# Order of the attention stages and the interleaved convolution and output-projection work in the unit loop

A Trainium2 kernel in Tile, reviewed for correctness before it was run.

## The reference

~~~python
import math
import jax, jax.numpy as jnp
from jax import lax
import numpy as np
D_MODEL = 1024
BATCH = 1
SEQ = 512
DEPTH = 1
N_META = 16
ATTN_HEADS = 4
ATTN_DK = 64
ATTN_DV = 2 * ATTN_DK
ATTN_WIDTH = ATTN_HEADS * ATTN_DV
CONV_WIDTH = D_MODEL - ATTN_WIDTH
CONV_K = 3
MIX_WIDTH = ATTN_WIDTH + CONV_WIDTH
Q_COLS = ATTN_HEADS * 2 * ATTN_DK
K_COLS = Q_COLS
V_COLS = ATTN_WIDTH
IN_COLS = Q_COLS + K_COLS + V_COLS + 3 * CONV_WIDTH
Q_BLOCK = 128
REL_BUCKETS = 32
REL_MAX_DIST = 128
PEER_HEADS = 8
PEER_NKEYS = 128
PEER_N = PEER_NKEYS * PEER_NKEYS
PEER_DQ = 256
PEER_TOPK = 16
PEER_CHUNK = 256
DEEPNORM_ALPHA = (2 * DEPTH) ** 0.25
DEEPNORM_BETA = (8 * DEPTH) ** -0.25
LN_EPS = 1e-5
RMS_EPS = 1e-5
NEG_BIG = -1e30
kernel_name = "hymba_diffattn_shortconv_peer_deepnorm"
def layer_norm(x, g, b):
    xf = x.astype(jnp.float32)
    mu = xf.mean(-1, keepdims=True)
    var = jnp.square(xf - mu).mean(-1, keepdims=True)
    return ((xf - mu) * lax.rsqrt(var + LN_EPS) * g.astype(jnp.float32) + b.astype(jnp.float32)).astype(x.dtype)
def t5_bucket(qpos, kpos):
    n = jnp.maximum(qpos[:, None] - kpos[None, :], 0)
    max_exact = REL_BUCKETS // 2
    nf = jnp.maximum(n, 1).astype(jnp.float32)
    large = max_exact + (jnp.log(nf / max_exact) / math.log(REL_MAX_DIST / max_exact)
                         * (REL_BUCKETS - max_exact)).astype(jnp.int32)
    large = jnp.minimum(large, REL_BUCKETS - 1)
    return jnp.where(n < max_exact, n, large)
def diff_attn_block(qb, qpos, k, v, kpos, rel_bias, lam):
    logits = jnp.einsum('bqhmd,bkhmd->bhmqk', qb.astype(jnp.float32), k.astype(jnp.float32)) * (ATTN_DK ** -0.5)
    bias = rel_bias.astype(jnp.float32)[t5_bucket(qpos, kpos)]
    bias = jnp.transpose(bias, (2, 0, 1))[None, :, None]
    mask = kpos[None, :] <= qpos[:, None]
    logits = jnp.where(mask, logits + bias, NEG_BIG)
    p = jax.nn.softmax(logits, axis=-1)
    attn = p[:, :, 0] - lam * p[:, :, 1]
    return jnp.einsum('bhqk,bkhd->bqhd', attn, v.astype(jnp.float32))
def differential_attention(q, k, v, rel_bias, lam, subln_g, lam_init):
    Bn, L = q.shape[0], q.shape[1]
    kpos = jnp.arange(L, dtype=jnp.int32)
    mpos = jnp.arange(N_META, dtype=jnp.int32)
    out_meta = diff_attn_block(q[:, :N_META], mpos, k[:, :N_META], v[:, :N_META], mpos, rel_bias, lam)
    n_blk = (L - N_META) // Q_BLOCK
    q_real = q[:, N_META:].reshape(Bn, n_blk, Q_BLOCK, ATTN_HEADS, 2, ATTN_DK)
    q_real = jnp.moveaxis(q_real, 1, 0)
    def one_block(args):
        qb, bi = args
        qpos = N_META + bi * Q_BLOCK + jnp.arange(Q_BLOCK, dtype=jnp.int32)
        return diff_attn_block(qb, qpos, k, v, kpos, rel_bias, lam)
    out_real = lax.map(one_block, (q_real, jnp.arange(n_blk, dtype=jnp.int32)))
    out_real = jnp.moveaxis(out_real, 0, 1).reshape(Bn, L - N_META, ATTN_HEADS, ATTN_DV)
    out = jnp.concatenate([out_meta, out_real], axis=1)
    out = out * lax.rsqrt(jnp.square(out).mean(-1, keepdims=True) + RMS_EPS)
    out = out * subln_g.astype(jnp.float32) * (1.0 - lam_init)
    return out.reshape(Bn, L, ATTN_WIDTH).astype(q.dtype)
def short_conv(z, w):
    return lax.conv_general_dilated(z, w[:, None, :].astype(z.dtype), window_strides=(1,),
                                    padding=[(CONV_K - 1, 0)],
                                    dimension_numbers=('NWC', 'WIO', 'NWC'),
                                    feature_group_count=CONV_WIDTH)
def peer(x, w_q, sub_keys, u, v):
    Bn, L, _ = x.shape
    T = Bn * L
    n_chunks = -(-T // PEER_CHUNK)
    pad = n_chunks * PEER_CHUNK - T
    xt = jnp.pad(x.reshape(T, D_MODEL), ((0, pad), (0, 0))).reshape(n_chunks, PEER_CHUNK, D_MODEL)
    def one_chunk(xc):
        q = (xc @ w_q).reshape(PEER_CHUNK, PEER_HEADS, 2, PEER_DQ // 2)
        s = jnp.einsum('thpd,hpnd->thpn', q.astype(jnp.float32), sub_keys.astype(jnp.float32))
        s1, i1 = lax.top_k(s[:, :, 0], PEER_TOPK)
        s2, i2 = lax.top_k(s[:, :, 1], PEER_TOPK)
        cand = (s1[..., :, None] + s2[..., None, :]).reshape(PEER_CHUNK, PEER_HEADS, PEER_TOPK * PEER_TOPK)
        sc, ci = lax.top_k(cand, PEER_TOPK)
        idx = (jnp.take_along_axis(i1, ci // PEER_TOPK, axis=-1) * PEER_NKEYS
               + jnp.take_along_axis(i2, ci % PEER_TOPK, axis=-1))
        g = jax.nn.softmax(sc, axis=-1)
        ue = u[idx]
        ve = v[idx]
        act = jax.nn.gelu(jnp.einsum('td,thkd->thk', xc, ue), approximate=False)
        return jnp.einsum('thk,thkd->td', (g * act).astype(xc.dtype), ve)
    out = lax.map(one_chunk, xt)
    return out.reshape(n_chunks * PEER_CHUNK, D_MODEL)[:T].reshape(Bn, L, D_MODEL)
def setup_inputs(seed: int = 0) -> dict:
    key = jax.random.key(seed)
    ks = jax.random.split(key, 24)
    f32 = jnp.float32
    nrm = lambda k, shape, s: jax.random.normal(k, shape, f32) * s
    col_scale = jnp.concatenate([
        jnp.ones((Q_COLS + K_COLS,), f32), jnp.full((V_COLS,), DEEPNORM_BETA, f32),
        jnp.ones((2 * CONV_WIDTH,), f32), jnp.full((CONV_WIDTH,), DEEPNORM_BETA, f32)])
    return {
        "x": nrm(ks[0], (BATCH, SEQ, D_MODEL), 1.0),
        "meta_tokens": nrm(ks[1], (N_META, D_MODEL), 1.0),
        "ln_in_g": 1.0 + nrm(ks[2], (D_MODEL,), 0.02),
        "ln_in_b": nrm(ks[3], (D_MODEL,), 0.02),
        "rel_bias": nrm(ks[4], (REL_BUCKETS, ATTN_HEADS), 0.5),
        "w_in": nrm(ks[5], (DEPTH, D_MODEL, IN_COLS), D_MODEL ** -0.5) * col_scale,
        "conv_w": nrm(ks[6], (DEPTH, CONV_K, CONV_WIDTH), CONV_K ** -0.5),
        "lambda_q1": nrm(ks[7], (DEPTH, ATTN_DK), 0.1),
        "lambda_k1": nrm(ks[8], (DEPTH, ATTN_DK), 0.1),
        "lambda_q2": nrm(ks[9], (DEPTH, ATTN_DK), 0.1),
        "lambda_k2": nrm(ks[10], (DEPTH, ATTN_DK), 0.1),
        "subln_g": 1.0 + nrm(ks[11], (DEPTH, ATTN_DV), 0.02),
        "w_out": nrm(ks[12], (DEPTH, MIX_WIDTH, D_MODEL), MIX_WIDTH ** -0.5) * DEEPNORM_BETA,
        "ln1_g": 1.0 + nrm(ks[13], (DEPTH, D_MODEL), 0.02),
        "ln1_b": nrm(ks[14], (DEPTH, D_MODEL), 0.02),
        "peer_w_q": nrm(ks[15], (DEPTH, D_MODEL, PEER_HEADS * PEER_DQ), D_MODEL ** -0.5),
        "peer_sub_keys": nrm(ks[16], (DEPTH, PEER_HEADS, 2, PEER_NKEYS, PEER_DQ // 2), (PEER_DQ // 2) ** -0.5),
        "peer_u": nrm(ks[17], (DEPTH, PEER_N, D_MODEL), D_MODEL ** -0.5),
        "peer_v": nrm(ks[18], (DEPTH, PEER_N, D_MODEL), DEEPNORM_BETA * PEER_HEADS ** -0.5),
        "ln2_g": 1.0 + nrm(ks[19], (DEPTH, D_MODEL), 0.02),
        "ln2_b": nrm(ks[20], (DEPTH, D_MODEL), 0.02),
    }
def reference(x, meta_tokens, ln_in_g, ln_in_b, rel_bias, w_in, conv_w, lambda_q1, lambda_k1,
              lambda_q2, lambda_k2, subln_g, w_out, ln1_g, ln1_b, peer_w_q, peer_sub_keys,
              peer_u, peer_v, ln2_g, ln2_b):
    Bn = x.shape[0]
    meta = jnp.broadcast_to(meta_tokens[None].astype(x.dtype), (Bn, N_META, D_MODEL))
    h = jnp.concatenate([meta, x], axis=1)
    h = layer_norm(h, ln_in_g, ln_in_b)
    L = h.shape[1]
    splits = [Q_COLS, Q_COLS + K_COLS, Q_COLS + K_COLS + V_COLS,
              Q_COLS + K_COLS + V_COLS + CONV_WIDTH, Q_COLS + K_COLS + V_COLS + 2 * CONV_WIDTH]
    for l in range(DEPTH):
        lam_init = 0.8 - 0.6 * math.exp(-0.3 * l)
        lam = (jnp.exp(jnp.dot(lambda_q1[l].astype(jnp.float32), lambda_k1[l].astype(jnp.float32)))
               - jnp.exp(jnp.dot(lambda_q2[l].astype(jnp.float32), lambda_k2[l].astype(jnp.float32)))
               + lam_init)
        proj = h @ w_in[l]
        q, k, v, gb, gc, z = jnp.split(proj, splits, axis=-1)
        q = q.reshape(Bn, L, ATTN_HEADS, 2, ATTN_DK)
        k = k.reshape(Bn, L, ATTN_HEADS, 2, ATTN_DK)
        v = v.reshape(Bn, L, ATTN_HEADS, ATTN_DV)
        attn_out = differential_attention(q, k, v, rel_bias, lam, subln_g[l], lam_init)
        conv_out = gb * short_conv(gc * z, conv_w[l])
        mix = jnp.concatenate([attn_out, conv_out], axis=-1) @ w_out[l]
        h = layer_norm(DEEPNORM_ALPHA * h + mix, ln1_g[l], ln1_b[l])
        ffn = peer(h, peer_w_q[l], peer_sub_keys[l], peer_u[l], peer_v[l])
        h = layer_norm(DEEPNORM_ALPHA * h + ffn, ln2_g[l], ln2_b[l])
    return h[:, N_META:]
_first_inputs = setup_inputs
def setup_inputs(seed=0):
    import zlib
    import numpy as np
    out = dict(_first_inputs(seed))
    spreads = {}
    factors = {'lambda_q1': 2.936,
     'lambda_k1': 4.178,
     'lambda_q2': 8.0,
     'lambda_k2': 8.0,
     'subln_g': 6.036,
     'ln2_g': 2.834,
     'ln2_b': 2.949}
    for name, (base, spread) in spreads.items():
        noise = np.random.default_rng([zlib.crc32(name.encode()), seed]).standard_normal(out[name].shape)
        drawn = base * np.exp(spread * noise) if base else spread * noise
        out[name] = __import__('jax').numpy.asarray(drawn.astype(out[name].dtype))
    for name, factor in factors.items():
        out[name] = (out[name] * factor).astype(out[name].dtype)
    return out
_narrow_inputs = setup_inputs
def setup_inputs(seed=0):
    out = dict(_narrow_inputs(seed))
    wider = {'lambda_q1': 12.0, 'lambda_k1': 12.0, 'lambda_k2': 3.88, 'ln2_g': 3.18, 'ln2_b': 3.19}
    for name, times in wider.items():
        mean = out[name].mean()
        out[name] = (mean + times * (out[name] - mean)).astype(out[name].dtype)
    return out
_drawn_inputs = setup_inputs
def setup_inputs(seed=0):
    import zlib
    import numpy as np
    out = dict(_drawn_inputs(seed))
    spreads = {}
    factors = {}
    for name, (base, spread) in spreads.items():
        noise = np.random.default_rng([zlib.crc32(name.encode()), seed]).standard_normal(out[name].shape)
        drawn = base * np.exp(spread * noise) if base else spread * noise
        out[name] = __import__('jax').numpy.asarray(drawn.astype(out[name].dtype))
    for name, factor in factors.items():
        out[name] = (out[name] * factor).astype(out[name].dtype)
    return out
~~~

## The kernel before

This version deadlocked:

~~~text
DeadlockException: Deadlock detected!
Tile wh_3407 (needed by I-3411, InstActivation from kernel.py::97) is waiting for a slot of tag 'wh' (without tag= or offset=, a tile's tag is its name) of pool 'wst' (bufs=3); all of that tag's slots are held by wh_2555, wh_2569, wh_3385.
Tile w_3797 (needed by I-3798, InstDMACopy from kernel.py::116) is waiting for a slot of tag 'w' (without tag= or offset=, a tile's tag is its name) of pool 'wst' (bufs=3); all of that tag's slots are held by w_3409, w_3415, w_3791.
Tile xh_2766 (needed by I-2768, InstActivation from kernel.py::104) is waiting for a slot of tag 'ph' of pool 'wk' (bufs=2); all of that tag's slots are held by ph_2551, ph_2720.
If the tiles on a line above must be live at the same time, raise bufs= for their tag or give some of them another tag.
  line 673, in kernel: with tile.TileContext(nc) as tc:
~~~

~~~python
import math
from contextlib import ExitStack
import numpy as np
import concourse.bass as bass
import concourse.tile as tile
from concourse import mybir
import concourse._compat as _compat
def _warn_once_fixed(msg, *args, **kwargs):
    kwargs.pop("level", None)
    pass
_compat.warn_once_per_call_stack = _warn_once_fixed
_compat.log.warn_once_per_call_stack = _warn_once_fixed
try:
    bass.log.warn_once_per_call_stack = _warn_once_fixed
except Exception:
    pass
F32 = mybir.dt.float32
F16 = mybir.dt.float16
I32 = mybir.dt.int32
U32 = mybir.dt.uint32
AF = mybir.ActivationFunctionType
OP = mybir.AluOpType
AX = mybir.AxisListType
P = 128
D = 1024
KT = D // P
NM = 16
T = 512
NT = T // P
L = NM + T
H = 4
DK = 64
PH = 8
NK = 128
K = 16
ALPHA = 2.0 ** 0.25
EPS = 1e-5
NEG = -1e30
LAM0 = 0.8 - 0.6 * math.exp(0.0)
WS = 256.0
GS = 64.0
RW = 655
NB = 32
DT = 3
TD = DT * P
CT = 32
TB = 16
UG = 2
GG = 8
NSP = 40
NR = 16
SIDE = 3.0
def _bcast(ap, n):
    return bass.AP(tensor=ap.tensor, offset=ap.offset, ap=[[0, P], [1, n]])
def build(tc, A, out):
    nc = tc.nc
    V, S, G, PE, SY = nc.vector, nc.scalar, nc.gpsimd, nc.tensor, nc.sync
    PSUM, DRAM = bass.MemoryType.PSUM, bass.MemoryType.DRAM
    st = ExitStack()
    per = st.enter_context(tc.tile_pool(name="per", bufs=1))
    small = st.enter_context(tc.tile_pool(name="small", bufs=4))
    dram = st.enter_context(tc.tile_pool(name="dram", bufs=1, space=DRAM))
    psA = st.enter_context(tc.tile_pool(name="psA", bufs=2, space=PSUM))
    ps_ = st.enter_context(ExitStack())
    psB = ps_.enter_context(tc.tile_pool(name="psB", bufs=6, space=PSUM))
    def bank(dt=F32):
        return psB.tile([P, 512 if dt == F32 else 1024], dt, name="b" if dt == F32 else "bh", tag="b")
    def bankA():
        return psA.tile([P, 512], F32, name="pa")
    x1 = [per.tile([P, D], F32, name=f"x1_{i}") for i in range(NT)]
    tTh = per.tile([P, KT, L], F16, name="tTh")
    tTl = per.tile([P, KT, L], F16, name="tTl")
    ident = per.tile([P, P], F16, name="ident")
    mhalf = per.tile([P, 1], F32, name="mhalf")
    V.memset(mhalf, -0.5)
    def rstd(var, n, eps):
        ve = small.tile([P, 1], F32, name="ve")
        y = small.tile([P, 1], F32, name="ry")
        t = small.tile([P, 1], F32, name="rt")
        V.tensor_scalar(ve[:n], var, eps, None, op0=OP.add)
        G.tensor_tensor(y[:n], ve[:n], mhalf[:n], op=OP.pow)
        V.scalar_tensor_tensor(t[:n], y[:n], y[:n], ve[:n], op0=OP.mult, op1=OP.mult)
        V.tensor_scalar(t[:n], t[:n], -0.5, 1.5, op0=OP.mult, op1=OP.add)
        V.tensor_tensor(y[:n], y[:n], t[:n], op=OP.mult)
        return y
    def layer_norm(x, n, g, b, pool_add):
        stt = small.tile([P, 2, 6], F32, name="bst")
        mv = small.tile([P, 2], F32, name="bmv")
        for c in range(2):
            V.bn_stats(stt[:n, c, :], x[:n, c * 512:(c + 1) * 512])
        V.bn_aggr(mv[:n], stt[:n])
        r = rstd(mv[:n, 1:2], n, EPS)
        V.tensor_scalar(x[:n], x[:n], mv[:n, 0:1], r[:n], op0=OP.subtract, op1=OP.mult)
        V.tensor_tensor(x[:n], x[:n], g[:n], op=OP.mult)
        (G if pool_add else V).tensor_tensor(x[:n], x[:n], b[:n], op=OP.add)
    def split(hi, lo, src, scale):
        S.activation(hi, src, AF.Copy, scale=scale)
        V.scalar_tensor_tensor(lo, src, scale, hi, op0=OP.mult, op1=OP.subtract)
    rw = ExitStack()
    wst = rw.enter_context(tc.tile_pool(name="wst", bufs=3, side="right"))
    def rows_to_T(x, n, c0, pool, lo_eng):
        xh = pool.tile([P, D], F16, name="xh", tag="ph")
        xl = pool.tile([P, D], F16, name="xl", tag="pl")
        S.activation(xh[:n], x[:n], AF.Copy)
        lo_eng.tensor_tensor(xl[:n], x[:n], xh[:n], op=OP.subtract)
        for s, d in ((xh, tTh), (xl, tTl)):
            p = bank(F16).rearrange("p (k t) -> p k t", k=KT)
            for k in range(KT):
                PE.transpose(p[:, k, :n], s[:n, k * P:(k + 1) * P], ident[:n, :n])
            (S.copy if d is tTh else V.tensor_copy)(d[:, :, c0:c0 + n], p[:, :, :n])
    def load_w(src, nb):
        wh = wst.tile([P, KT, 512], F16, name="wh")
        wl = wst.tile([P, KT, 512], F16, name="wl")
        for hf in range(2):
            w = wst.tile([P, 4, 512], F32, name="w")
            SY.dma_start(w, src[nb, :, hf * 4:hf * 4 + 4, :])
            for j in range(2):
                s = slice(hf * 4 + j * 2, hf * 4 + j * 2 + 2)
                split(wh[:, s, :], wl[:, s, :], w[:, j * 2:j * 2 + 2, :], WS)
        return wh, wl
    def mm3(o, lh, ll, rh, rl, nk, first=True, last=True):
        n = 0
        for k in range(nk):
            for a, b in ((lh, rh), (lh, rl), (ll, rh)):
                PE.matmul(o, a(k), b(k), start=first and n == 0, stop=last and n == 3 * nk - 1)
                n += 1
    def top16(o, oi, x, tmp):
        V.max(o[:, 0:8], x)
        V.max_index(oi[:, 0:8], o[:, 0:8], x)
        V.match_replace(out=tmp, in_to_replace=o[:, 0:8], in_values=x, imm_value=-3.0e38)
        V.max(o[:, 8:16], tmp)
        V.max_index(oi[:, 8:16], o[:, 8:16], tmp)
    with ExitStack() as s1:
        q = s1.enter_context(tc.tile_pool(name="q", bufs=1))
        lnv = [q.tile([P, D], F32, name=f"lnv{j}") for j in range(2)]
        xm = q.tile([NM, D], F32, name="xm", tag="gc")
        SY.dma_start(x1[0], A["x"][0:P, :])
        SY.dma_start(ident, A["ident"])
        SY.dma_start(lnv[0], _bcast(A["ln_in_g"], D))
        SY.dma_start(lnv[1], _bcast(A["ln_in_b"], D))
        SY.dma_start(xm, A["meta_tokens"])
        wv = load_w(A["w_in"], 2)
        for i in range(1, NT):
            SY.dma_start(x1[i], A["x"][i * P:(i + 1) * P, :])
        wkk = load_w(A["w_in"], 1)
        bias = [q.tile([P, L], F32, name=f"bias{h}") for h in range(H)]
        with tc.tile_pool(name="bt", bufs=2) as btp:
            oh = btp.tile([NB + 1, RW], F32, name="bkt", bufs=1)
            G.dma_start(oh, A["bucket"])
            rb = btp.tile([NB + 1, H], F32, name="rb", bufs=1)
            V.memset(rb[NB:NB + 1, :], NEG)
            G.dma_start(rb[:NB, :], A["rel_bias"])
            for h in range(H):
                rbb = btp.tile([NB + 1, P], F32, name="rbb")
                V.tensor_copy(rbb, rb[:, h:h + 1].to_broadcast([NB + 1, P]))
                row = btp.tile([P, RW], F32, name="row")
                for c0, c1 in ((0, 512), (512, RW)):
                    p = bank()
                    PE.matmul(p[:, :c1 - c0], rbb, oh[:, c0:c1], start=True, stop=True)
                    S.copy(row[:, c0:c1], p[:, :c1 - c0])
                scr = dram.tile([P, RW], F32, name=f"scr{h}")
                G.dma_start(scr, row)
                sk = scr[:, :]
                G.dma_start(bias[h], bass.AP(tensor=sk.tensor, offset=sk.offset + 127,
                                             ap=[[RW - 1, P], [1, L]]))
        wk = s1.enter_context(tc.tile_pool(name="wk", bufs=2))
        qh = q.tile([P, H, T], F16, name="qh")
        ql = q.tile([P, H, T], F16, name="ql")
        kh = q.tile([P, H, L], F16, name="kh")
        kl = q.tile([P, H, L], F16, name="kl")
        vh = q.tile([P, NT, T], F16, name="vh")
        vl = q.tile([P, NT, T], F16, name="vl")
        vmh = q.tile([NM, T], F16, name="vmh")
        vml = q.tile([NM, T], F16, name="vml")
        mixh = q.tile([P, KT, T], F16, name="mixh")
        mixl = q.tile([P, KT, T], F16, name="mixl")
        gc = q.tile([P, 4, 2 + T], F32, name="gc", tag="gc")
        def projT(w, c, r0, r1):
            p = bank()
            cs = slice(c * P, (c + 1) * P)
            mm3(p[:, :r1 - r0], lambda k: w[0][:, k, cs], lambda k: w[1][:, k, cs],
                lambda k: tTh[:, k, r0:r1], lambda k: tTl[:, k, r0:r1], KT)
            return p[:, :r1 - r0]
        for i in (0, -1, 1, 2, 3):
            n = NM if i < 0 else P
            r0 = 0 if i < 0 else NM + i * P
            x = xm if i < 0 else x1[i]
            layer_norm(x, n, *lnv, pool_add=i > 0)
            rows_to_T(x, n, r0, wk, G if i > 0 else V)
            p = bank()
            mm3(p[:n], lambda k: tTh[:, k, r0:r0 + n], lambda k: tTl[:, k, r0:r0 + n],
                lambda k: wv[0][:, k, :], lambda k: wv[1][:, k, :], KT)
            if i < 0:
                split(vmh, vml, p[:n], 1.0 / WS)
            else:
                split(vh[:, i, :], vl[:, i, :], p[:n], 1.0 / WS)
        lam = q.tile([P, 1], F32, name="lam")
        lv = q.tile([P, 4, DK], F32, name="lv")
        for j, n in enumerate(("lambda_q1", "lambda_k1", "lambda_q2", "lambda_k2")):
            G.dma_start(lv[:, j, :], _bcast(A[n], DK))
        ld = q.tile([P, 2], F32, name="ld")
        for j in range(2):
            V.scalar_tensor_tensor(lv[:, 2 * j, :], lv[:, 2 * j, :], 1.0, lv[:, 2 * j + 1, :],
                                   op0=OP.mult, op1=OP.mult, accum_out=ld[:, j:j + 1])
        S.activation(ld, ld, AF.Exp)
        V.tensor_tensor(lam, ld[:, 0:1], ld[:, 1:2], op=OP.subtract)
        V.tensor_scalar(lam, lam, LAM0, None, op0=OP.add)
        sg = q.tile([P, P], F32, name="sg")
        G.dma_start(sg, _bcast(A["subln_g"], P))
        V.tensor_scalar(sg, sg, 1.0 - LAM0, None, op0=OP.mult)
        cw = q.tile([P, 4, 3], F32, name="cw")
        G.dma_start(cw, A["conv_w"])
        G.dma_start(lnv[0], _bcast(A["ln1_g"], D))
        G.dma_start(lnv[1], _bcast(A["ln1_b"], D))
        wq_ = load_w(A["w_in"], 0)
        for h in range(H):
            split(kh[:, h, :NM], kl[:, h, :NM], projT(wkk, h, 0, NM), 1.0 / WS)
            split(kh[:, h, NM:], kl[:, h, NM:], projT(wkk, h, NM, L), 1.0 / WS)
        for i in range(NT):
            S.activation(x1[i], x1[i], AF.Copy, scale=ALPHA)
        for h in range(H):
            split(qh[:, h, :], ql[:, h, :], projT(wq_, h, NM, L), 1.0 / WS)
        W = {}
        def conv_gc(c):
            if c == 0:
                W["gc"] = load_w(A["w_in"], 4)
            S.activation(gc[:, c, :2], projT(W["gc"], c, NM - 2, NM), AF.Copy, scale=1.0 / WS)
            S.activation(gc[:, c, 2:], projT(W["gc"], c, NM, L), AF.Copy, scale=1.0 / WS)
        def conv_z(c):
            if c == 0:
                W["z"] = load_w(A["w_in"], 5)
            for s, r0, r1 in ((slice(0, 2), NM - 2, NM), (slice(2, 2 + T), NM, L)):
                V.scalar_tensor_tensor(gc[:, c, s], projT(W["z"], c, r0, r1), 1.0 / WS, gc[:, c, s],
                                       op0=OP.mult, op1=OP.mult)
        def conv_gb(c):
            if c == 0:
                W["gb"] = load_w(A["w_in"], 3)
            y = wk.tile([P, T], F32, name="y", bufs=1)
            V.tensor_scalar(y, gc[:, c, 2:], cw[:, c, 2:3], None, op0=OP.mult)
            V.scalar_tensor_tensor(y, gc[:, c, 1:1 + T], cw[:, c, 1:2], y, op0=OP.mult, op1=OP.add)
            V.scalar_tensor_tensor(y, gc[:, c, :T], cw[:, c, 0:1], y, op0=OP.mult, op1=OP.add)
            V.scalar_tensor_tensor(y, projT(W["gb"], c, NM, L), 1.0 / WS, y, op0=OP.mult, op1=OP.mult)
            S.activation(mixh[:, 4 + c, :], y, AF.Copy)
            V.tensor_tensor(mixl[:, 4 + c, :], y, mixh[:, 4 + c, :], op=OP.subtract)
        def out_proj(i, nb):
            for b in range(2):
                if ("wo", b) not in W:
                    W["wo", b] = load_w(A["w_out"], b)
            p = bank()
            w = W["wo", nb]
            ts = slice(i * P, (i + 1) * P)
            mm3(p, lambda k: mixh[:, k, ts], lambda k: mixl[:, k, ts],
                lambda k: w[0][:, k, :], lambda k: w[1][:, k, :], KT)
            c = slice(nb * 512, nb * 512 + 512)
            V.scalar_tensor_tensor(x1[i][:, c], p, 1.0 / WS, x1[i][:, c], op0=OP.mult, op1=OP.add)
            if nb == 1:
                last = i == NT - 1
                layer_norm(x1[i], P, *lnv, pool_add=not last)
                rows_to_T(x1[i], P, NM + i * P, wk, V if last else G)
        lg_, pp_, o_ = {}, {}, {}
        def att_a(i, h):
            c0 = 384 - P * i
            w = NM + P * (i + 1)
            lg = wk.tile([P, 2, L], F32, name="lg")
            qs = slice(i * P, (i + 1) * P)
            for m in range(2):
                r = slice(m * DK, (m + 1) * DK)
                for f0 in range(0, w, 512):
                    f1 = min(w, f0 + 512)
                    p = bankA()
                    mm3(p[:, :f1 - f0], lambda k: qh[r, h, qs], lambda k: ql[r, h, qs],
                        lambda k: kh[r, h, f0:f1], lambda k: kl[r, h, f0:f1], 1)
                    V.scalar_tensor_tensor(lg[:, m, f0:f1], p[:, :f1 - f0], DK ** -0.5,
                                           bias[h][:, c0 + f0:c0 + f1], op0=OP.mult, op1=OP.add)
            nm = small.tile([P, 2], F32, name="nm")
            z = small.tile([P, 2], F32, name="z")
            V.tensor_reduce(nm, lg[:, :, :w], axis=AX.X, op=OP.max, negate=True)
            for m in range(2):
                S.activation(lg[:, m, :w], lg[:, m, :w], AF.Exp, bias=nm[:, m:m + 1],
                             accum_out=z[:, m:m + 1])
            ph = wk.tile([P, 2, L], F16, name="ph")
            pl = wk.tile([P, 2, L], F16, name="pl")
            S.activation(ph[:, :, :w], lg[:, :, :w], AF.Copy)
            G.tensor_tensor(pl[:, :, :w], lg[:, :, :w], ph[:, :, :w], op=OP.subtract)
            pp_[i, h] = ph, pl, z
        def att_b(i, h):
            nb = i + 1
            ph, pl, z = pp_.pop((i, h))
            pT = wk.tile([P, 2, 2, NT, P], F16, name="pT")
            pTm = wk.tile([NM, 2, 2, P], F16, name="pTm")
            tm = bank(F16).rearrange("p (a m t) -> p a m t", a=4, m=2)
            for a, s in enumerate((ph, pl)):
                t = bank(F16).rearrange("p (m b t) -> p m b t", m=2, b=4)
                for m in range(2):
                    PE.transpose(tm[:NM, a, m, :], s[:, m, :NM], ident)
                    for b in range(nb):
                        PE.transpose(t[:, m, b, :], s[:, m, NM + b * P:NM + (b + 1) * P], ident)
                (S.copy if a == 0 else V.tensor_copy)(pT[:, a, :, :nb, :], t[:, :, :nb, :])
            S.copy(pTm, tm[:NM, :2])
            po = bank()
            hs = slice(h * P, (h + 1) * P)
            for m in range(2):
                o = po[:, m * P:(m + 1) * P]
                mm3(o, lambda k: pTm[:, 0, m, :], lambda k: pTm[:, 1, m, :],
                    lambda k: vmh[:, hs], lambda k: vml[:, hs], 1, last=False)
                mm3(o, lambda k: pT[:, 0, m, k, :], lambda k: pT[:, 1, m, k, :],
                    lambda k: vh[:, k, hs], lambda k: vl[:, k, hs], nb, first=False)
            rz = small.tile([P, 2], F32, name="rz")
            V.reciprocal(rz, z)
            V.tensor_tensor(rz[:, 1:2], rz[:, 1:2], lam, op=OP.mult)
            o0 = wk.tile([P, P], F32, name="o0")
            o1 = wk.tile([P, P], F32, name="o1")
            V.tensor_scalar(o1, po[:, P:2 * P], rz[:, 1:2], None, op0=OP.mult)
            V.scalar_tensor_tensor(o0, po[:, :P], rz[:, 0:1], o1, op0=OP.mult, op1=OP.subtract)
            ss = small.tile([P, 1], F32, name="ss")
            V.scalar_tensor_tensor(o1, o0, 1.0 / P, o0, op0=OP.mult, op1=OP.mult, accum_out=ss)
            r = rstd(ss, P, EPS)
            V.scalar_tensor_tensor(o0, o0, r, sg, op0=OP.mult, op1=OP.mult)
            oh_ = wk.tile([P, 2, P], F16, name="ohl")
            S.activation(oh_[:, 0, :], o0, AF.Copy)
            V.tensor_tensor(oh_[:, 1, :], o0, oh_[:, 0, :], op=OP.subtract)
            o_[i, h] = oh_
        def att_c(i, h):
            oh_ = o_.pop((i, h))
            t = bank(F16)
            for a in range(2):
                PE.transpose(t[:, a * P:(a + 1) * P], oh_[:, a, :], ident)
            S.copy(mixh[:, h, i * P:(i + 1) * P], t[:, :P])
            V.tensor_copy(mixl[:, h, i * P:(i + 1) * P], t[:, P:2 * P])
        units = [(i, h) for i in range(NT) for h in range(H)]
        fill = [(f, (c,)) for f in (conv_gc, conv_z, conv_gb) for c in range(4)]
        att_a(*units[0])
        for n, u in enumerate(units):
            if n + 1 < len(units):
                att_a(*units[n + 1])
            if fill:
                f, args = fill.pop(0)
                f(*args)
            att_b(*u)
            if n:
                att_c(*units[n - 1])
                if units[n - 1][1] == H - 1:
                    fill += [(out_proj, (units[n - 1][0], nb)) for nb in range(2)]
        att_c(*units[-1])
        fill += [(out_proj, (NT - 1, nb)) for nb in range(2)]
        for f, args in fill:
            f(*args)
    per2 = st.enter_context(tc.tile_pool(name="per2", bufs=1))
    iot = per2.tile([P, NK, TB], F16, name="iot")
    SY.dma_start(iot, A["iota"])
    sv = [per2.tile([P, PH, 2, K], F32, name=f"sv{i}") for i in range(NT)]
    iv = [per2.tile([P, PH, 2, K], U32, name=f"iv{i}") for i in range(NT)]
    gscr = dram.tile([DT, P // CT, P, NK, CT], F32, name="gscr")
    ascr = dram.tile([NK, P, TD], F32, name="ascr")
    idx = per2.tile([P, P], I32, name="idx")
    gat = per2.tile([P, P], F32, name="gat")
    gact = per2.tile([P, P], F32, name="gact")
    acc = per2.tile([P, D], F32, name="acc")
    up = st.enter_context(tc.tile_pool(name="up", bufs=2))
    with ExitStack() as s5:
        kp = s5.enter_context(tc.tile_pool(name="kp", bufs=1, side="right"))
        keyh = kp.tile([P, PH, 2, NK], F16, name="keyh")
        keyl = kp.tile([P, PH, 2, NK], F16, name="keyl")
        wqs = {0: load_w(A["w_q"], 0)}
        for hf in range(2):
            kf = kp.tile([P, 4, 2, NK], F32, name="kf")
            SY.dma_start(kf, A["keysT"][:, 4 * hf:4 * hf + 4])
            split(keyh[:, 4 * hf:4 * hf + 4], keyl[:, 4 * hf:4 * hf + 4], kf, WS)
        for nb in range(4):
            if nb < 3:
                wqs[nb + 1] = load_w(A["w_q"], nb + 1)
            w = wqs.pop(nb)
            pq = [bank() for _ in range(4)]
            for r0, r1 in (((0, 384), (384, 512)) if nb == 0 else ((0, 512),)):
                for c in range(4):
                    cs = slice(c * P, (c + 1) * P)
                    mm3(pq[c][:, r0:r1], lambda k: w[0][:, k, cs], lambda k: w[1][:, k, cs],
                        lambda k: tTh[:, k, NM + r0:NM + r1], lambda k: tTl[:, k, NM + r0:NM + r1], KT)
            for hh in range(2):
                h = nb * 2 + hh
                pqh = kp.tile([P, 2, T], F16, name="pqh", bufs=2)
                pql = kp.tile([P, 2, T], F16, name="pql", bufs=2)
                for j in range(2):
                    split(pqh[:, j, :], pql[:, j, :], pq[2 * hh + j], 1.0 / WS)
                for i in range(NT):
                    ts = slice(i * P, (i + 1) * P)
                    p = bankA()
                    for j in range(2):
                        mm3(p[:, j * NK:(j + 1) * NK], lambda k: pqh[:, j, ts], lambda k: pql[:, j, ts],
                            lambda k: keyh[:, h, j, :], lambda k: keyl[:, h, j, :], 1)
                    sc = kp.tile([P, 2, NK], F32, name="sc", bufs=4)
                    s2 = kp.tile([P, 2, NK], F32, name="s2", bufs=2)
                    S.activation(sc, p[:, :2 * NK].rearrange("p (j n) -> p j n", j=2), AF.Copy,
                                 scale=1.0 / WS)
                    for j in range(2):
                        top16(sv[i][:, h, j], iv[i][:, h, j], sc[:, j], s2[:, j])
    rw.close()
    gw = st.enter_context(tc.tile_pool(name="gw", bufs=4))
    actp = st.enter_context(tc.tile_pool(name="actp", bufs=NR))
    tk = ExitStack()
    tkp = tk.enter_context(tc.tile_pool(name="tkp", bufs=1, side="right"))
    NC_ = 80
    def finish_topk(i):
        cand = tkp.tile([P, PH, NC_], F32, name="cand")
        c2 = tkp.tile([P, PH, NC_], F32, name="c2")
        a_, b_ = sv[i][:, :, 0, :], sv[i][:, :, 1, :]
        V.tensor_tensor(cand[:, :, :16], a_[:, :, 0:1].to_broadcast([P, PH, 16]), b_, op=OP.add)
        V.tensor_tensor(cand[:, :, 16:72].rearrange("p h (a b) -> p h a b", a=7),
                        a_[:, :, 1:8].unsqueeze(3).to_broadcast([P, PH, 7, 8]),
                        b_[:, :, 0:8].unsqueeze(2).to_broadcast([P, PH, 7, 8]), op=OP.add)
        V.tensor_tensor(cand[:, :, 72:], a_[:, :, 8:], b_[:, :, 0:1].to_broadcast([P, PH, 8]), op=OP.add)
        sc = tkp.tile([P, PH, K], F32, name="tsc")
        ci = tkp.tile([P, PH, K], U32, name="tci")
        for h in range(PH):
            top16(sc[:, h], ci[:, h], cand[:, h], c2[:, h])
            if h % 4 == 3:
                yield 3.0
        t = [tkp.tile([P, PH, K], U32, name=f"ti{j}") for j in range(2)]
        f = [tkp.tile([P, PH, K], F32, name=f"tf{j}") for j in range(4)]
        V.tensor_scalar(t[0], ci, 3, None, op0=OP.logical_shift_right)
        V.tensor_scalar(t[1], ci, 7, None, op0=OP.bitwise_and)
        V.tensor_copy(f[0], t[0])
        V.tensor_copy(f[1], t[1])
        V.scalar_tensor_tensor(f[2], f[0], 9.0, f[1], op0=OP.is_equal, op1=OP.mult)
        V.tensor_tensor(f[1], f[1], f[2], op=OP.subtract)
        V.tensor_scalar(f[3], f[0], 1.0, 8.0, op0=OP.is_equal, op1=OP.mult)
        ab = tkp.tile([P, 2, PH, K], F16, name="ab")
        V.tensor_tensor(ab[:, 1], f[1], f[3], op=OP.add)
        V.tensor_scalar(f[0], f[0], -1.0, 0.0, op0=OP.add, op1=OP.max)
        V.tensor_tensor(ab[:, 0], f[0], f[2], op=OP.add)
        ivh = tkp.tile([P, PH, 2, K], F16, name="ivh")
        V.tensor_copy(ivh, iv[i])
        yield 2.0
        sel = [tkp.tile([P, PH, K], F16, name=f"sel{j}") for j in range(2)]
        for j in range(2):
            o = tkp.tile([P, PH, K, K], F16, name="soh")
            V.tensor_tensor(o, ab[:, j].unsqueeze(2).to_broadcast([P, PH, K, K]),
                            iot[:, :K, :].unsqueeze(1).to_broadcast([P, PH, K, K]), op=OP.is_equal)
            (V if i == 0 else G).tensor_tensor(
                o, o, ivh[:, :, j, :].unsqueeze(3).to_broadcast([P, PH, K, K]), op=OP.mult)
            for m in (8, 4, 2):
                V.tensor_tensor(o[:, :, :m, :], o[:, :, :m, :], o[:, :, m:2 * m, :], op=OP.add)
            V.tensor_tensor(sel[j], o[:, :, 0, :], o[:, :, 1, :], op=OP.add)
            yield 2.6
        d = tkp.tile([P, PH, K], F32, name="td")
        V.tensor_tensor(d, sc, sc[:, :, 0:1].to_broadcast([P, PH, K]), op=OP.subtract)
        S.activation(d, d, AF.Exp)
        z = tkp.tile([P, PH], F32, name="tz")
        V.tensor_reduce(z, d, axis=AX.X, op=OP.add)
        V.reciprocal(z, z)
        V.tensor_tensor(d, d, z.unsqueeze(2).to_broadcast([P, PH, K]), op=OP.mult)
        fl = lambda x: x.rearrange("p h k -> p (h k)")
        if i == 0:
            V.tensor_copy(gat, fl(d))
            V.scalar_tensor_tensor(fl(f[0]), fl(sel[0]), float(NK), fl(sel[1]), op0=OP.mult, op1=OP.add)
            V.tensor_copy(idx, fl(f[0]))
            yield 1.2
            return
        gh = tkp.tile([P, 2, P], F16, name="gh")
        S.activation(gh[:, 0, :], fl(d), AF.Copy, scale=GS)
        V.scalar_tensor_tensor(gh[:, 1, :], fl(d), GS, gh[:, 0, :], op0=OP.mult, op1=OP.subtract)
        p = bank(F16)
        for j, s in enumerate((fl(sel[0]), fl(sel[1]), gh[:, 0, :], gh[:, 1, :])):
            PE.transpose(p[:, j * P:(j + 1) * P], s, ident)
        gT = tkp.tile([P, 4, P], F16, name="gT", bufs=2)
        S.copy(gT, p[:, :4 * P].rearrange("p (a b) -> p a b", a=4))
        yield 1.2
        mid = lambda x: x.unsqueeze(1).to_broadcast([P, NK, TB])
        for c in range(P // CT):
            stg = tkp.tile([P, NK, CT], F32, name="stg", bufs=2)
            for b0 in range(0, CT, TB):
                ts = slice(c * CT + b0, c * CT + b0 + TB)
                o1 = tkp.tile([P, NK, TB], F16, name="oh1", bufs=2)
                o2 = tkp.tile([P, NK, TB], F16, name="oh2", bufs=2)
                rh = tkp.tile([P, NK, TB], F16, name="rh", bufs=2)
                rl = tkp.tile([P, NK, TB], F16, name="rl", bufs=2)
                V.tensor_tensor(o2, iot, mid(gT[:, 1, ts]), op=OP.is_equal)
                G.tensor_tensor(rl, o2, mid(gT[:, 3, ts]), op=OP.mult)
                V.tensor_tensor(rh, o2, mid(gT[:, 2, ts]), op=OP.mult)
                V.tensor_tensor(o1, iot, mid(gT[:, 0, ts]), op=OP.is_equal)
                for t0 in range(0, TB, 4):
                    pg = bank()
                    for tt in range(4):
                        for r, fl_ in ((rh, True), (rl, False)):
                            PE.matmul(pg[:, tt * NK:(tt + 1) * NK], r[:, :, t0 + tt], o1[:, :, t0 + tt],
                                      start=fl_, stop=not fl_)
                    S.copy(stg[:, :, b0 + t0:b0 + t0 + 4].rearrange("p n t -> p t n"),
                           pg.rearrange("p (t n) -> p t n", t=4))
                yield 3.4
            S.dma_start(gscr[i - 1, c], stg)
    ut = {}
    def u_prod(n1):
        g, j = divmod(n1, UG)
        if j == 0:
            ut[g] = up.tile([P, UG, KT, NK], F32, name="uf")
            SY.dma_start(ut[g], A["uT"][g])
        uh = up.tile([P, KT, NK], F16, name="uh", bufs=3)
        ul = up.tile([P, KT, NK], F16, name="ul", bufs=3)
        split(uh, ul, ut[g][:, j], WS)
        p = bankA()
        mm3(p[:, :TD], lambda k: uh[:, k, :], lambda k: ul[:, k, :],
            lambda k: tTh[:, k, NM + P:], lambda k: tTl[:, k, NM + P:], KT)
        a = actp.tile([P, TD], F32, name="act")
        S.activation(a, p[:, :TD], AF.Gelu, scale=1.0 / WS)
        return a
    def gather():
        for j in range(P):
            u = gw.tile([P, D], F32, name="grow")
            G.indirect_dma_start(out=u, out_offset=None, in_=A["peer_u"],
                                 in_offset=bass.IndirectOffsetOnAxis(ap=idx[:, j:j + 1], axis=0))
            V.scalar_tensor_tensor(u, u, 1.0, x1[0], op0=OP.mult, op1=OP.mult,
                                   accum_out=gact[:, j:j + 1])
            yield
        S.activation(gact, gact, AF.Gelu)
        V.tensor_tensor(gact, gact, gat, op=OP.mult)
        for j in range(P):
            u = gw.tile([P, D], F32, name="grow")
            G.indirect_dma_start(out=u, out_offset=None, in_=A["peer_v"],
                                 in_offset=bass.IndirectOffsetOnAxis(ap=idx[:, j:j + 1], axis=0))
            if j == 0:
                V.tensor_scalar(acc, u, gact[:, 0:1], None, op0=OP.mult)
            else:
                V.scalar_tensor_tensor(acc, u, gact[:, j:j + 1], acc, op0=OP.mult, op1=OP.add)
            yield
    for i in range(1, NT):
        S.activation(x1[i], x1[i], AF.Copy, scale=ALPHA)
    def side_work():
        for i in range(NT):
            yield from finish_topk(i)
    side = side_work()
    budget = 0.0
    ACT = {}
    for n1 in range(NSP + NR):
        ACT[n1] = u_prod(n1)
        if n1 < NSP:
            S.dma_start(ascr[n1], ACT.pop(n1))
        budget += SIDE
        while budget > 0:
            c = next(side, None)
            if c is None:
                break
            budget -= c
    for _ in side:
        pass
    tk.close()
    ps_.close()
    psO = st.enter_context(tc.tile_pool(name="psO", bufs=1, space=PSUM))
    vp = st.enter_context(tc.tile_pool(name="vp", bufs=2, side="right"))
    po = [[psO.tile([P, 512], F32, name=f"po{i}{c}") for c in range(2)] for i in range(DT)]
    gb2 = [vp.tile([P, D], F32, name=f"ln2{j}", bufs=1) for j in range(2)]
    SY.dma_start(gb2[0], _bcast(A["ln2_g"], D))
    SY.dma_start(gb2[1], _bcast(A["ln2_b"], D))
    nsg, nrg = NSP // GG, NR // GG
    sp = list(range(nsg))
    rs = list(range(nsg, nsg + nrg))
    di = list(range(nsg + nrg, NK // GG))
    order = []
    while sp or rs or di:
        for l, n in ((rs, 1), (di, 2), (sp, 1)):
            for _ in range(n):
                if l:
                    order.append(l.pop(0))
    light = set(range(nsg + nrg))
    tot = sum(1 if g in light else 2 for g in order)
    gth = gather()
    gbud = 0.0
    seen = 0
    def finish(i):
        for c in range(2):
            cs = slice(c * 512, c * 512 + 512)
            V.scalar_tensor_tensor(x1[i][:, cs], po[i - 1][c], 1.0 / (WS * GS), x1[i][:, cs],
                                   op0=OP.mult, op1=OP.add)
        layer_norm(x1[i], P, *gb2, pool_add=i < NT - 1)
        SY.dma_start(out[i * P:(i + 1) * P, :], x1[i])
    for gi, g in enumerate(order):
        gr = vp.tile([P, DT * (P // CT), GG, CT], F32, name="gr")
        SY.dma_start(gr, gscr[:, :, :, g * GG:(g + 1) * GG, :].rearrange("i c p n t -> p (i c) n t"))
        late = []
        for j in range(GG):
            n1 = g * GG + j
            if n1 in ACT:
                a = ACT.pop(n1)
            elif n1 < NSP:
                if j % 2 == 0:
                    a2 = vp.tile([P, 2, TD], F32, name="aload")
                    SY.dma_start(a2, ascr[n1:n1 + 2].rearrange("n p t -> p n t"))
                a = a2[:, j % 2, :]
            else:
                a = u_prod(n1)
            if j % UG == 0:
                vf = vp.tile([P, UG, D], F32, name="vf")
                SY.dma_start(vf, A["vL"][n1 // UG])
            vh = vp.tile([P, D], F16, name="pvh", bufs=3)
            vl = vp.tile([P, D], F16, name="pvl", bufs=3)
            split(vh, vl, vf[:, j % UG, :], WS)
            w = vp.tile([P, TD], F32, name="w")
            wh = vp.tile([P, TD], F16, name="wwh")
            wl = vp.tile([P, TD], F16, name="wwl")
            V.tensor_tensor(w.rearrange("p (c t) -> p c t", t=CT), a.rearrange("p (c t) -> p c t", t=CT),
                            gr[:, :, j, :], op=OP.mult)
            S.activation(wh, w, AF.Copy)
            G.tensor_tensor(wl, w, wh, op=OP.subtract)
            end = gi == len(order) - 1 and j >= GG - 2
            if not end:
                for i in range(DT):
                    ts = slice(i * P, (i + 1) * P)
                    for x, y, f in ((wh, vh, True), (wh, vl, False), (wl, vh, False)):
                        for c in range(2):
                            PE.matmul(po[i][c], x[:, ts], y[:, c * 512:(c + 1) * 512],
                                      start=f and seen == 0, stop=False)
            else:
                late.append((wh, wl, vh, vl))
            seen += 1
            gbud += 2 * P / (tot * GG * 0.93) * (1 if g in light else 2)
            while gbud >= 1:
                gbud -= 1
                if next(gth, 0) == 0:
                    gbud = -1e9
                    V.scalar_tensor_tensor(x1[0], x1[0], ALPHA, acc, op0=OP.mult, op1=OP.add)
                    layer_norm(x1[0], P, *gb2, pool_add=True)
                    SY.dma_start(out[0:P, :], x1[0])
        if late:
            for i in range(DT):
                ts = slice(i * P, (i + 1) * P)
                for k, (wh, wl, vh, vl) in enumerate(late):
                    for x, y, l in ((wh, vh, False), (wh, vl, False), (wl, vh, True)):
                        for c in range(2):
                            PE.matmul(po[i][c], x[:, ts], y[:, c * 512:(c + 1) * 512],
                                      start=False, stop=l and k == len(late) - 1)
                finish(i + 1)
    assert gbud < -1e6
    st.close()
def layout(inp):
    f = lambda n: np.asarray(inp[n])
    a = {}
    a["x"] = f("x")[0]
    a["meta_tokens"] = f("meta_tokens")
    for n in ("ln_in_g", "ln_in_b", "rel_bias"):
        a[n] = f(n)
    for n in ("ln1_g", "ln1_b", "ln2_g", "ln2_b", "subln_g", "lambda_q1", "lambda_k1",
              "lambda_q2", "lambda_k2"):
        a[n] = f(n)[0]
    blk = lambda w: w.reshape(KT, P, -1, 512).transpose(2, 1, 0, 3)
    a["w_in"] = blk(f("w_in")[0])
    a["w_out"] = blk(f("w_out")[0])
    a["conv_w"] = f("conv_w")[0].reshape(3, 4, P).transpose(2, 1, 0)
    a["w_q"] = blk(f("peer_w_q")[0])
    a["keysT"] = f("peer_sub_keys")[0].transpose(3, 0, 1, 2)
    u, v = f("peer_u")[0], f("peer_v")[0]
    a["peer_u"], a["peer_v"] = u, v
    a["uT"] = u.reshape(NK // UG, UG, NK, KT, P).transpose(0, 4, 1, 3, 2)
    a["vL"] = v.reshape(NK // UG, UG, NK, D).transpose(0, 2, 1, 3)
    a["iota"] = np.broadcast_to(np.arange(NK, dtype=np.float16)[:, None], (P, NK, TB))
    a["ident"] = np.eye(P, dtype=np.float16)
    d = 527 - np.arange(RW)
    n = np.maximum(d, 0)
    lg = 16 + (np.log(np.maximum(n, 1).astype(np.float32) / np.float32(16))
               / np.float32(math.log(8)) * np.float32(16)).astype(np.int32)
    bk = np.where(n < 16, n, np.minimum(lg, NB - 1))
    oh = np.zeros((NB + 1, RW), np.float32)
    oh[bk, np.arange(RW)] = d >= 0
    oh[NB] = d < 0
    a["bucket"] = oh
    return {k: np.ascontiguousarray(v) for k, v in a.items()}
def kernel(**inputs):
    import concourse.bacc as _bacc
    from concourse.bass_utils import run_bass_kernel_spmd as _run
    nc = _bacc.Bacc("TRN2", target_bir_lowering=False, num_devices=1)
    arrays = layout(inputs)
    aps = {k: nc.dram_tensor(k, a.shape, mybir.dt.from_np(a.dtype), kind="ExternalInput").ap()
           for k, a in arrays.items()}
    out = nc.dram_tensor("out_0_dram", (T, D), F32, kind="ExternalOutput").ap()
    with tile.TileContext(nc) as tc:
        build(tc, aps, out)
    r = _run(nc, [arrays], core_ids=[0])
    return r.results[0]["out_0_dram"].reshape(1, T, D)
~~~

## The change

The attention loop software-pipelines 16 (block, head) units: the logits and softmax of the next unit, the value product of the current one, and the write-back of the previous one. One filler piece per trip (convolution, then output projection with layer norm and transposition) keeps TensorE busy. The change issues `att_b` of the current unit ahead of the filler. The unit's probability tiles are then consumed before the filler asks for staging tiles of the same tags.

~~~diff
--- before.py
+++ after.py
@@ -332,12 +332,12 @@
         att_a(*units[0])
         for n, u in enumerate(units):
             if n + 1 < len(units):
                 att_a(*units[n + 1])
+            att_b(*u)
             if fill:
                 f, args = fill.pop(0)
                 f(*args)
-            att_b(*u)
             if n:
                 att_c(*units[n - 1])
                 if units[n - 1][1] == H - 1:
                     fill += [(out_proj, (units[n - 1][0], nb)) for nb in range(2)]
~~~

## The check

The check is the build for the chip, then a run in the instruction-level simulator with its race detector on. The run must end, and the outputs must be finite and agree with the reference within bounds. The ways it can end:

A. it passes
B. a data race: two accesses to the same memory (SBUF, PSUM or DRAM) that nothing orders, a PSUM bank conflict among them
C. a semaphore race: a wait that different increments can meet, or an increment or clear that is not ordered with a wait and can change what the wait sees
D. deadlock or hang: instructions wait on each other for ever, whether the build finds the cycle, the simulator stops, or the run times out
E. NaN or inf turns up in an output or on the way
F. wrong values: finite, but they differ from the reference by more than the check allows
G. a read of memory that was never written or still holds another tile's data, or an access out of bounds
H. the build refuses the kernel: no space, an operand or instruction that the hardware rules do not allow, or a check of the builder such as low-precision accumulation
I. the chip stops the program with an error

## The review, before the run

**Slots of `ph` and `pl` (highest risk).** `rows_to_T` takes `xh` with `tag="ph"` and `xl` with `tag="pl"` from `wk` (bufs=2), the tags that `att_a` uses.

In the old order, trip n held ph[n] and ph[n+1] when `out_proj(i, 1)` asked for `xh`. ph[n] is freed only by the transposes in `att_b(n)`. Those write `psB` tiles of tag `b`, and their slots come after the banks of `rows_to_T` in code order. That closes the reported cycle.

In the new order the sequence is `att_a(n+1)`, `att_b(n)`, filler, `att_c(n-1)`. At the filler only ph[n+1] is live, so `xh` is the second of two. It ends inside `rows_to_T`, and the next `att_a` again makes two. The largest count over all trips is 2, at n=13 (`out_proj(0,1)`) as well. At n=15 there is no next `att_a`.

**The other two lines of the message.** `wh_2555` and `wh_2569` are the two `w_out` halves and `wh_3385` is `w_q` block 0. `w_q` block 1 waits for `w_out` to be finished, and the `w` wait hangs on that. Both follow from the stalled output projection. In code order `wst` never needs more than three live `wh`.

**Remaining tags, walked in code order.** Each tag is allocated in code order. In straight code like this kernel's, where no two tags share bytes, if code order never needs more live tiles than `bufs`, the earliest unfinished instruction can always go.
- `ohl`: made in `att_b(n)`, read in `att_c(n)` one trip later, after `att_b(n+1)`. Two live, bufs=2.
- `z` in `small`: two live, bufs=4. `pT`, `pTm`, `o0`, `o1` and `lg` die inside their function. `y` (bufs=1) dies inside `conv_gb`.
- `psB`: `att_b` needs at most `tm` plus two `t`, then `po`. The projection and `rows_to_T` need one or two, and `pq` needs four. Six suffice.
- `actp`: 16 held for n1 40..55. The order list starts with a resident group, so eight are free before `u_prod(56)`.
- `late`: two `wwh`/`wwl` of two, two `pvh`/`pvl` of three.

**Data order.** The filler reads nothing from `att_b` of the same trip. Convolution runs at n=0..11. `out_proj(0,·)` runs at n=12,13 and needs `att_c` of units 0..3, done by n=4. `out_proj(1,·)` runs at n=14,15 and needs unit 7, done at n=8. `out_proj` rewrites `tTh`/`tTl` only after the last `projT` of `conv_gb` at n=11. Tile keeps these as tracked dependencies.

**Space.** In the attention stage the pools come to about 33.6K + 1.3K + 73.7K (`wst`) + 69.8K (`q`) + 32.3K (`wk`), or 210.6 kB. The Trainium skill's "SBUF — State Buffer" page gives about 208 KiB usable, 212,992 bytes, so this fits narrowly. The top-k stage is about 206 kB. PSUM is 2+6 banks, then 2+6 after `ps_.close()`. The reorder changes no size.

**PSUM accumulation.** In `po` of `att_b`, the m=0 group is complete before the m=1 `start` clears the bank's bits. The Trainium skill's "PSUM — Partial Sum Buffer" page says such a clear leaves data in place. `pq`, `pg` and the two key groups also run one after another. The six final banks start only at `seen == 0`.

**Indices and unwritten reads.** The skewed bias read gives d = 400 + p − f. With `c0 = 384 - P * i` that becomes qpos − kpos, and the last column is 527. `lg` is read only up to `w`, and `pT` only up to `nb`. The candidate decode (16 + 56 + 8 = 80) covers every pair that can reach the top 16. The gather generator takes 256 steps and the budget supplies about 275, so the final assert holds.

**Numerics.** The three-term fp16 split with scale 256 is untouched, and each sum keeps its order.

**Least trusted place.** The `ph`/`pl` sharing between `rows_to_T` and `att_a` has exactly zero spare slots. After that come the raw `bass.AP` read of `scr` and the top-k's sensitivity to near ties. The change affects neither of those two.

Chances: A 0.82, B 0.02, C 0.01, D 0.06, E 0.02, F 0.04, G 0.01, H 0.02, I 0.00.

Forecast: A.

## The result

The version passed the check.

## Why

**The earlier try.** With the filler ahead of `att_b(*u)`, the build stopped in a deadlock. With those lines swapped and nothing else changed, the check passes. The pair therefore decides that the place of `att_b` was the fault.

**Where the cycle was.** The first twelve trips pop the convolution pieces, so `out_proj(0, 0)` runs in trip 12 and `out_proj(0, 1)` in trip 13. The tile numbers agree when tiles and instructions are counted in code order.
- `ph_2551` and three more numbers come just before `wh_2555`, the first `w_out` half. That places it in `att_a` of unit 13, trip 12.
- Counting on through `out_proj(0, 0)`, `att_b` of unit 12, `att_c` of unit 11 and the next `att_a` gives `ph_2720` for unit 14.
- Counting through `out_proj(0, 1)` and its layer norm gives `xh_2766`.

In code order the two holders come first, then the waiter `xh`, then `att_b` of unit 13, which would have freed `ph_2551`. That `att_b` needs banks of tag `b`. The banks of `rows_to_T` precede them, and their first write is a transpose that reads `xh` or `xl`. So `xh` waited for `ph`, whose readers waited behind the banks of `xh`.

**Why the new order holds.** In trip 13, `att_b` of unit 13 now precedes `xh = pool.tile([P, D], F16, name="xh", tag="ph")` in code. Its banks come first, its transposes read `ph` and `pl` of unit 13, and both slots come free. Only unit 14's pair is live when `xh` and `xl` ask, so two slots suffice. Trip 15 has no next `att_a`, and its `rows_to_T` finds free slots.

**The other waits.** `wh_2555` and `wh_2569` are the `w_out` halves. `wh_3385` and `wh_3407` are `w_q` blocks 0 and 1. They differ by 22 numbers: 14 for one `load_w` and 8 for the two `kf` rounds. Block 1 needs one of three slots: those of the `w_out` halves come back when the output projection has finished, and that of block 0 after products that read the `tTh` and `tTl` which the output projection rewrites. The `w` line follows, because `w_3409` and `w_3415` are block 1's staging halves.

**What the swap could have broken.** The filler reads nothing that `att_b` of its own trip makes. `out_proj(0, ·)` needs units 0 to 3, written back by trip 4. `oh_` now waits across two fillers, where before it was one, for `att_c`, with two live against `bufs=2`. The PSUM groups and the order of each sum are unchanged.

**Small slips.** Putting the filler back ahead of `att_b` returns the deadlock shown. Raising `bufs` for `ph` and `pl` to three would add 2 × 2112 = 4224 bytes to about 210.6 kB, beyond the 212,992 bytes that the review took as usable (not run). Freeing only `ph` would leave `xl` waiting on `pl` (not run).

**Not settled.** No output error is printed, so the numerical margin is unknown. The passing run's slot occupancy is not shown either; the counts above come from the code.

## On a chip

The Trainium skill's "ScalarE: Activation LUTs" page describes `Exp` as a piecewise cubic that is not fp32-exact, with up to 165 ULP measured. A simulator pass leaves open whether a chip's rounding moves a near tie in the PEER top-k, which the code selects with `V.max` and `V.max_index` on computed scores; nothing shown measures that margin. No chip run is shown.

## The review in hindsight

The forecast was right. The deciding step was tying `xh` and `xl` to the tags `ph` and `pl`, then counting live tiles where the filler asks: "At the filler only ph[n+1] is live, so `xh` is the second of two." It also saw why `att_b` could not overtake the filler before, through the code-order slots of the banks tagged `b`.

It then looked for a second cycle behind the first. It read the `wh` and `w` lines of the message as consequences and walked the remaining tags, including `ohl`, whose lifetime the swap stretches across one more filler. That closed the main route to another deadlock.

One step was broader than needed. "In the old order, trip n held ph[n] and ph[n+1]" names no trip for the failure; only trip 13 both runs `rows_to_T` and holds two units' tiles, and the numbers in the message confirm it. The identity of the `wh` holders was stated without the count that proves it. Neither affects the forecast.

## What to carry to other kernels

When a helper borrows a tag from a pipelined stage, count the live tiles of that tag at the point of the call, in code order and for each trip that reaches it. If the tile that would free a slot is read only by later code, check whether that code also waits for banks or slots first written after the helper's own. Consuming the old tile before the borrower asks can mend such a deadlock without another slot. After mending one cycle, sort the other lines of the message into causes and consequences, and recount every tag whose lifetime the new order stretches.
